# A change to a kernel

A Trainium2 kernel in Tile. Each change is traced through the code before it is run; then its result is given, and at the end why.

## The inputs

From the reference program:

~~~python
D_MODEL = 1024
BATCH = 1
SEQ = 1024
DEPTH = 1
DEC_BATCH = 8
DEC_SEQ = 16
PAST_LEN = 512
CHUNK = 64
Q_BLOCK = 128
A_HEADS = 4
A_QK_DIM = 64
A_V_DIM = 128
A_WIDTH = A_HEADS * A_V_DIM
R_HEADS = 4
R_K_DIM = 128
R_V_DIM = 128
R_WIDTH = R_HEADS * R_V_DIM
D_FF = 2816
CONV_W = 3
N_BUCKETS = 32
MAX_DISTANCE = 128
ROPE_BASE = 10000.0
EPS = 1e-6
NEG_INF = -1e30
kernel_name = 'hymba_diffattn_retnet_convffn_adaln_step'
_first_inputs = setup_inputs
_narrow_inputs = setup_inputs
~~~

The reference program's inputs, by name, type and shape:

~~~text
x_prompt: float32 [1, 1024, 1024]
x_sample: float32 [8, 16, 1024]
cache_k: float32 [1, 8, 512, 4, 128]
cache_v: float32 [1, 8, 512, 4, 128]
state_ret: float32 [1, 8, 4, 128, 128]
state_conv: float32 [1, 8, 2, 5632]
c_prompt: float32 [1, 1024]
c_sample: float32 [8, 1024]
w_ada: float32 [1, 1024, 6144]
b_ada: float32 [1, 6144]
g_mix: float32 [1, 1024]
w_in: float32 [1, 1024, 3584]
lambda_q1: float32 [1, 64]
lambda_k1: float32 [1, 64]
lambda_q2: float32 [1, 64]
lambda_k2: float32 [1, 64]
g_sub_a: float32 [1, 128]
g_sub_r: float32 [1, 128]
w_out: float32 [1, 1024, 1024]
g_ffn: float32 [1, 1024]
w_up: float32 [1, 1024, 5632]
w_conv: float32 [1, 3, 5632]
b_conv: float32 [1, 5632]
w_down: float32 [1, 2816, 1024]
rel_bias: float32 [32, 4]
g_final: float32 [1024]
~~~

## The kernel

This version passes the check below. Parts that the changes do not touch are left out, as marked.

~~~python
from contextlib import ExitStack
import concourse.bass as bass
import concourse.tile as tile
from concourse import mybir
from concourse._compat import with_exitstack
F32 = mybir.dt.float32
F32R = mybir.dt.float32r
BF16 = mybir.dt.bfloat16
ACTF = mybir.ActivationFunctionType
ALU = mybir.AluOpType
AX = mybir.AxisListType
PSUM = bass.MemoryType.PSUM
D = 1024
SEQ = 1024
# ... lines 15 to 17 left out
NT = 9
NTOK = 1152
NH = 4
DFF = 2816
NFT = DFF // 128
TS = 5
# ... lines 24 to 26 left out
U0 = 2 + SEQ
UW = 2 + SEQ + NB * (TD + 2)
YW = UW - 2
C_ID, C_J, C_J16, C_SELD, C_SEL, C_HALF, C_SUM = 0, 128, 256, 384, 512, 768, 770
C_W = 802
# ... lines 32 to 35 left out
def body(ctx: ExitStack, tc: tile.TileContext, i):
    nc = tc.nc
    V, S, G, T = nc.vector, nc.scalar, nc.gpsimd, nc.tensor
    gam = [1.0 - 2.0 ** (-5.0 - h) for h in range(NH)]
    def pool(name, bufs=1, **kw):
        return tc.tile_pool(name=name, bufs=bufs, **kw)
    def split(hi, lo, src):
        S.copy(hi, src)
        V.tensor_tensor(out=lo, in0=src, in1=hi.bitcast(F32), op=ALU.subtract)
    def mm3(out, sh, sl, mh, ml, first, last):
        T.matmul(out, lhsT=sh, rhs=mh, start=first, stop=False)
        T.matmul(out, lhsT=sh, rhs=ml, start=False, stop=False)
        T.matmul(out, lhsT=sl, rhs=mh, start=False, stop=last)
    d_qs = tc.dram_tile([128, NH, NB * 2 * TD], F32, name="d_qs")
    d_ks = tc.dram_tile([NH, 128, 128], F32, name="d_ks")
    d_r = {n: tc.dram_tile([NTOK, 512], F32, name="d_" + n) for n in ("qr", "kr", "vr", "gr")}
    d_m = tc.dram_tile([4, 128, NTOK], F32, name="d_m")
    d_x1 = tc.dram_tile([NTOK, D], F32, name="d_x1")
    d_on = tc.dram_tile([NTOK, 512], F32, name="d_on")
    d_b = tc.dram_tile([NH, 384], F32, name="d_b")
    cst = ctx.enter_context(pool("cst"))
    ident_all = cst.tile([128, C_W], F32, name="ident_all")
    ident = ident_all[:, C_ID:C_ID + 128]
    anti = ident_all[:, C_J:C_J + 128]
    anti16 = ident_all[:, C_J16:C_J16 + 128]
    seld = ident_all[:, C_SELD:C_SELD + 128]
# ... lines 62 to 64 left out
    S.activation(out=warm, in_=nhalf[:, 0:1], func=ACTF.Silu)
    cv = cst.tile([128, 242], F32, name="cv")
    cv1, cv2, cv3 = cv[:, 0:106], cv[:, 106:194], cv[:, 194:242]
    g_mix, g_ffn = cv1[:, 0:8], cv1[:, 8:16]
# ... lines 69 to 74 left out
    mA = [cst.tile([128, 8, 9], F32, name=f"mA{a}") for a in range(2)]
    mB = [cst.tile([128, 8, 9], F32, name=f"mB{a}") for a in range(2)]
    hp = ctx.enter_context(pool("h"))
    hhi = hp.tile([128, 8, NTOK], F32R, name="hhi")
    hx_st = ExitStack()
    hx = hx_st.enter_context(pool("hx")).tile([128, TS, D], F32, name="hx")
# ... lines 81 to 84 left out
    wst = ExitStack()
    aux = wst.enter_context(pool("stg", side="right"))
    wp = wst.enter_context(pool("w", side="right"))
    def w4(shape, dt, name):
        return wp.tile(shape, dt, tag="w4", bufs=6, name=name)
    psd = ctx.enter_context(pool("psd", space=PSUM))
    def dn():
        return psd.tile([128, 512], F32, tag="dn", bufs=2, name="dn")
    def tp():
        return psd.tile([128, 4, 128], F32, tag="tp", bufs=2, name="tp")
    w_in = i["w_in"]
    def xrow(t):
        return i["x_prompt"][t * 128:(t + 1) * 128, :] if t < 8 else i["x_sample"]
    def rstd_of(pl, ss, n, dim):
        r = pl.tile([128, n], F32, tag="rstd", bufs=3, name="rstd")
        V.tensor_scalar(out=r, in0=ss, scalar1=1.0 / dim, scalar2=EPS, op0=ALU.mult, op1=ALU.add)
        G.tensor_tensor(out=r, in0=r, in1=nhalf[:, 0:n], op=ALU.pow)
        return r
    def load_w(base, c, tiles=None, parts=False):
# ... lines 104 to 106 left out
        def part(q):
# ... lines 108 to 111 left out
            return lambda: split(a[q // 2][:, sl], b[q // 2][:, sl], raw)
        w_ = [(a[k // 4][:, k % 4], b[k // 4][:, k % 4]) for k in range(8)]
        if parts:
            return w_, part
        for q in range(4):
            part(q)()
        return w_
    def load_wt(base, c):
        a, b = (w4([128, 8, 128], F32R, "w") for _ in range(2))
        for q in range(2):
# ... lines 122 to 124 left out
            split(a[:, 4 * q:4 * q + 4], b[:, 4 * q:4 * q + 4], raw)
# ... lines 126 to 132 left out
    def dense(pfx, base, c, w_, rope):
        for t in range(NT):
            ps_ = dn()
            for k in range(8):
                mm3(ps_[:, 0:256], hs(hhi, k, t), hs(hlo, k, t), w_[k][0], w_[k][1], k == 0, k == 7)
# ... lines 138 to 140 left out
    def add_dense(pfx, base, c, tiles=None):
        units.append([lambda: load_w(base, c, tiles and tiles()), lambda w_: dense(pfx, base, c, w_, prog["rope"]), None])
# ... lines 143 to 147 left out
    def later(ns, fn):
        pend.append((prog["now"] + ns, fn))
    def step():
        while pend and pend[0][0] <= prog["now"]:
            pend.pop(0)[1]()
        if prog["cur"] is None:
            prefetch()
            u = units.pop(0)
# ... lines 156 to 164 left out
    def fill(ns):
# ... lines 166 to 171 left out
        while pend and pend[0][0] <= prog["now"]:
            pend.pop(0)[1]()
# ... lines 174 to 177 left out
    def drain_all():
        while units or prog["cur"]:
            step()
        while pend:
            pend.pop(0)[1]()
    def evac(pfx, c, t, ps_, rope=None):
        d = dst_of(pfx, c)(t)
        sg = aux.tile([128, 256], F32, tag="sg", bufs=3, name="sg")
        if pfx in ("qr", "kr"):
# ... lines 187 to 190 left out
                nc.sync.dma_start(cs, i["rope"][t * 128:(t + 1) * 128])
            tm = aux.tile([128, 2, 2, 64], F32, tag="rot", bufs=2, name="rot")
            pv = ps_.rearrange("p (h a d) -> p h a d", h=2, a=2)
            sb = cs[:, 1].unsqueeze(1).to_broadcast([128, 2, 64])
            V.tensor_tensor(out=sg.rearrange("p (a d) -> p a d", d=64), in0=ps_.rearrange("p (a d) -> p a d", d=64),
                            in1=cs[:, 0].unsqueeze(1).to_broadcast([128, 4, 64]), op=ALU.mult)
            V.scalar_tensor_tensor(out=tm[:, :, 0], in0=pv[:, :, 1], scalar=-1.0, in1=sb, op0=ALU.mult, op1=ALU.mult)
            V.tensor_tensor(out=tm[:, :, 1], in0=pv[:, :, 0], in1=sb, op=ALU.mult)
            G.tensor_tensor(out=sg, in0=sg, in1=tm.rearrange("p h a d -> p (h a d)"), op=ALU.add)
        elif pfx == "gr":
            S.activation(out=sg, in_=ps_, func=ACTF.Silu)
        elif t % 2:
            S.copy(sg, ps_)
        else:
            V.tensor_copy(sg, ps_)
        nc.scalar.dma_start(d, sg)
    def dst_of(pfx, c):
        if pfx == "v":
            a, b = i["v_prompt"], i["v_sample"]
            return lambda t: (a[t * 128:(t + 1) * 128, c:c + 256] if t < 8 else b[:, c:c + 256])
        d = d_r[pfx]
        return lambda t: d[t * 128:(t + 1) * 128, c:c + 256]
    def small_norm(pl, src, n, bufs=2):
        sq = pl.tile([128, n, 128], F32, tag="t2", bufs=bufs, name="sq")
        V.tensor_tensor(out=sq, in0=src, in1=src, op=ALU.mult)
        ss = pl.tile([128, n], F32, tag="ssn", bufs=2, name="ssn")
        V.tensor_reduce(out=ss, in_=sq, op=ALU.add, axis=AX.X)
        r = rstd_of(pl, ss, n, 128)
        V.tensor_tensor(out=src, in0=src, in1=r.unsqueeze(2).to_broadcast([128, n, 128]), op=ALU.mult)
# ... lines 220 to 229 stand in the diff
        rows3 = sp.tile([48, 128], F32, name="rows3")
        rws = [(rows1[0:8], i["g_mix"]), (rows1[8:16], i["g_ffn"]), (rows1[16:17], i["g_sub_a"]),
               (rows1[17:18], i["g_sub_r"]), (rows1[18:62], i["b_conv"]), (rows1[62:106], i["w_conv"][0:1]),
# ... lines 233 to 256 stand in the diff
        def c_flip():
# ... lines 258 to 264 stand in the diff
            for src, n, c0 in ((rows1, 106, 0), (rows2, 88, 106), (rows3, 48, 194)):
# ... lines 266 to 272 stand in the diff
            xt = xts[t]
            S.activation(out=xT[:, :, t * 128:(t + 1) * 128], in_=xt.rearrange("p (k f) -> p k f", f=128), func=ACTF.Square, accum_out=ssx[:, t:t + 1])
            r = rx[:, t:t + 1]
            G.tensor_scalar(out=r, in0=ssx[:, t:t + 1], scalar1=1.0 / D, scalar2=EPS, op0=ALU.mult, op1=ALU.add)
            G.tensor_tensor(out=r, in0=r, in1=nhalf[:, 0:1], op=ALU.pow)
        def x_mul(t):
            V.tensor_scalar_mul(xts[t], xts[t], rx[:, t:t + 1])
        def x_flip(t, q):
            pt = dn().rearrange("p (a b) -> p a b", a=4) if q and t < TS else tp()
            for k in range(4):
                T.transpose(pt[:, k], xts[t][:, (4 * q + k) * 128:(4 * q + k + 1) * 128], ident)
            if t in ((0, 1, 2, 4) if q else (0, 1, 3, 5, 7)):
                V.tensor_copy(xT[:, 4 * q:4 * q + 4, t * 128:(t + 1) * 128], pt)
            else:
                S.copy(xT[:, 4 * q:4 * q + 4, t * 128:(t + 1) * 128], pt)
        for t in range(TS + 1):
            if t < TS:
                x_sq(t)
                x_mul(t)
# ... lines 292 to 314 stand in the diff
            for cc in range(4):
                T.transpose(pt[:, cc], ada_sb[th][:, cc * 128:(cc + 1) * 128], ident)
            return pt.rearrange("p c (j r) -> p j c r", j=4)
        def put(dst, pv, j0):
            V.tensor_copy(dst.rearrange("p (j c) r -> p j c r", j=2), pv[:, j0:j0 + 2, :, 0:9])
        def scale1(dst, g):
            V.scalar_tensor_tensor(out=dst, in0=dst, scalar=1.0,
# ... lines 322 to 357 stand in the diff
            p1 = min(t1 * 128, SEQ)
            V.tensor_scalar(out=xk[:, t0 * 128:p1], in0=xk[:, t0 * 128:p1], scalar1=A[:, 0:1], scalar2=B[:, 0:1],
                            op0=ALU.mult, op1=ALU.add)
            if t1 == NT:
                xv = xk[:, SEQ:].rearrange("p (b t) -> p b t", t=TD)
                for m_, op in ((A, ALU.mult), (B, ALU.add)):
                    V.tensor_tensor(out=xv, in0=xv, in1=m_[:, 1:9].unsqueeze(2).to_broadcast([128, NB, TD]), op=op)
            split(*(z_[:, kt, t0 * 128:t1 * 128] for z_ in (hhi, hlo)), xk[:, t0 * 128:t1 * 128])
        def acc_k(kt, ts):
            for t in ts:
                ps_ = acc[t // 2][:, t % 2 * 256:t % 2 * 256 + 256]
                first = kt == 0 and t % 2 == 0
                T.matmul(ps_, lhsT=hs(hhi, kt, t), rhs=w0[kt][0], start=first, stop=False, skip_group_check=True)
                T.matmul(ps_, lhsT=hs(hhi, kt, t), rhs=w0[kt][1], start=False, stop=False, skip_group_check=True)
                T.matmul(ps_, lhsT=hs(hlo, kt, t), rhs=w0[kt][0], start=False, stop=(kt == 7), skip_group_check=True)
# ... lines 373 to 379 stand in the diff
            elif z_ == "x":
                x_dma(n)
            else:
# ... lines 383 to 391 stand in the diff
                x_mul(nx[0])
        def run(tok):
            z_, n = tok[0], int(tok[1:] or 0)
            if z_ == "a":
# ... lines 396 to 406 stand in the diff
                x_next()
            elif z_ == "w":
                sps[n]()
            elif z_ == "r":
                row_flip()
# ... lines 412 to 419 stand in the diff
            evac("v", 0, t, acc[t // 2][:, t % 2 * 256:t % 2 * 256 + 256])
        lv = xl(256, "lv").rearrange("p (a b) -> p a b", b=64)
        for n_, nm in enumerate(("lambda_q1", "lambda_k1", "lambda_q2", "lambda_k2")):
            src = i[nm]
            nc.sync.dma_start(lv[:, n_], bass.AP(src.tensor, src.offset, [[0, 128], [1, 64]]))
        lp = sp.tile([128, 2, 64], F32, name="lp")
        V.tensor_tensor(out=lp, in0=lv[:, 0::2], in1=lv[:, 1::2], op=ALU.mult)
        ls = sp.tile([128, 2], F32, name="ls")
        V.tensor_reduce(out=ls, in_=lp, op=ALU.add, axis=AX.X)
        S.activation(out=ls, in_=ls, func=ACTF.Exp)
        V.tensor_tensor(out=nlam, in0=ls[:, 1:2], in1=ls[:, 0:1], op=ALU.subtract)
        V.tensor_scalar_add(nlam, nlam, -LAM0)
        V.scalar_tensor_tensor(out=lamcol, in0=ident_all[:, C_HALF + 1:C_HALF + 2], scalar=nlam,
                               in1=ident_all[:, C_HALF:C_HALF + 1], op0=ALU.mult, op1=ALU.add)
        oh = xl(384, "oh")[0:32]
        rb = sp.tile([32, NH], F32, name="rb")
        nc.sync.dma_start(oh, i["onehot"])
        nc.sync.dma_start(rb, i["rel_bias"])
        pb = ps.tile([128, 512], F32, tag="pa", bufs=1, name="pb")
        T.matmul(pb[0:NH, 0:384], lhsT=rb, rhs=oh, start=True, stop=True)
        bv = sp.tile([NH, 384], F32, name="bv")
        V.tensor_copy(bv, pb[0:NH, 0:384])
        nc.sync.dma_start(d_b, bv)
        pv = ada_third(1)
        put(mB[1], pv, 2)
        pv = ada_third(2)
        put(mA[1], pv, 0)
        scale1(mA[1], g_ffn)
        wx = with_extra(sp)
# ... lines 449 to 454 left out
    man = ExitStack()
    man.enter_context(tc.manual_schedule(engines={mybir.EngineType.PE}))
    with ExitStack() as st:
        ap = st.enter_context(pool("attn"))
        nb = ap.tile([128, NH, 256], F32, name="nb")
        pva = st.enter_context(pool("psa", space=PSUM))
        def sc():
            return pva.tile([128, 1024], F32, tag="sc", bufs=2, name="sc")
        def build_nb():
            for h in range(NH):
                hk = ap.tile([128, 256], F32, tag="t2", bufs=2, name="hk")
                nc.sync.dma_start(hk, bass.AP(d_b.tensor, d_b.offset + h * 384, [[1, 128], [1, 256]]))
                p_ = tp().rearrange("p a b -> p (a b)")
                T.matmul(p_[:, 0:256], lhsT=anti, rhs=hk, start=True, stop=True)
                S.copy(nb[:, h], p_[:, 0:256])
            V.memset(nb[0:64, :, 192:256], NEG)
        kqs = {}
        def k_out(h, blk, n, kf):
            hc = h * 128
            p_ = tp()
            for t in range(3):
                T.transpose(p_[:, t], kf[:, t], ident)
# ... lines 477 to 482 left out
        def dense_t(nm, h, w_):
            a, b = w_
            kqs.setdefault(h, {})
            tl = kqs[h]
            for z_ in ("khi", "klo") if nm == "k" else ("qs",):
                tl[z_] = ap.tile([128, 2, SEQ], F32R, tag=z_, bufs=2, name=z_)
            L, H = slice(0, 64), slice(64, 128)
            for blk in range(3):
# ... lines 491 to 497 left out
                if nm == "q":
                    qs = tl["qs"]
                    for x_, z_, hf in ((L, H, 0), (H, L, 1)):
                        S.activation(out=qs[x_, hf, sl], in_=pb[x_, 0:n], func=ACTF.Copy, scale=0.125)
                        V.scalar_tensor_tensor(out=qs[z_, hf, sl], in0=pb[x_, 0:n], scalar=0.125,
                                               in1=qs[x_, hf, sl].bitcast(F32), op0=ALU.mult, op1=ALU.subtract)
                    if blk == 2:
                        st_ = aux.tile([128, NB, 2, TD], F32, tag="ss", bufs=1, name="st_")
                        G.memset(st_, 0.0)
                        for x_, hf in ((L, 0), (H, 1)):
                            S.activation(out=st_[x_, :, hf], in_=pb[x_, 256:384].rearrange("p (b t) -> p b t", t=TD),
# ... lines 509 to 512 left out
                S.copy(kf.rearrange("p a b -> p (a b)"), pb[:, 0:384])
                khi, klo = tl["khi"], tl["klo"]
                for x_, z_, hf in ((L, H, 0), (H, L, 1)):
                    S.copy(khi[x_, hf, sl], pb[x_, 0:n])
                    V.tensor_tensor(out=klo[x_, hf, sl], in0=pb[x_, 0:n], in1=khi[x_, hf, sl].bitcast(F32),
                                    op=ALU.subtract)
                    G.tensor_copy(khi[z_, hf, sl], khi[x_, hf, sl])
                    G.tensor_copy(klo[z_, hf, sl], klo[x_, hf, sl])
# ... lines 521 to 523 left out
        def add_t(nm, base, h):
            units.append([lambda: load_wt(base, h * 128), lambda w_: dense_t(nm, h, w_), None])
# ... lines 526 to 529 left out
        def scores(h, kq, qb):
            khi, klo, qs = (kq[z_] for z_ in ("khi", "klo", "qs"))
            nk = (qb + 1) * 128
            e = ap.tile([128, 2, SEQ], F32, tag="e", bufs=2, name="e")
            sm = ap.tile([128, 8], F32, tag="sm", bufs=3, name="sm")
            for hf in range(2):
                s_ = sc()
                for c in range(0, nk, 512):
                    n = min(512, nk - c)
                    for p, kk in enumerate((khi, klo)):
                        T.matmul(s_[:, c:c + n], lhsT=qs[:, hf, qb * 128:qb * 128 + 128],
                                 rhs=kk[:, hf, c:c + n], start=(p == 0), stop=(p == 1))
                lo_ = max(nk - 256, 0)
                V.tensor_tensor(out=s_[:, lo_:nk], in0=s_[:, lo_:nk],
                                in1=nb[:, h, 256 - (nk - lo_):256], op=ALU.add)
                V.tensor_reduce(out=sm[:, hf:hf + 1], in_=s_[:, 0:nk], op=ALU.max, axis=AX.X, negate=True)
                S.activation(out=e[:, hf, 0:nk], in_=s_[:, 0:nk], func=ACTF.Exp,
                             bias=sm[:, hf:hf + 1], scale=1.0, accum_out=sm[:, 2 + hf:3 + hf])
            V.reciprocal(out=sm[:, 4:6], in_=sm[:, 2:4])
            V.scalar_tensor_tensor(out=sm[:, 6:7], in0=sm[:, 2:3], scalar=sm[:, 5:6], in1=nlam,
                                   op0=ALU.mult, op1=ALU.mult)
            V.scalar_tensor_tensor(out=e[:, 0, 0:nk], in0=e[:, 1, 0:nk], scalar=sm[:, 6:7],
                                   in1=e[:, 0, 0:nk], op0=ALU.mult, op1=ALU.add)
            return e, sm
        o4s = {}
        def flip(h, vt, qb, e, sm):
            pTs = []
            for n4 in range(0, qb + 1, 4):
                m = min(4, qb + 1 - n4)
                p_ = tp()
                for n in range(m):
                    T.transpose(p_[:, n], e[:, 0, (n4 + n) * 128:(n4 + n + 1) * 128], ident)
                pT = ap.tile([128, 4, 128], F32, tag="pT", bufs=3, name="pT")
                S.copy(pT[:, 0:m], p_[:, 0:m])
                pTs.append(pT)
            return pTs
        def weighted(h, vt, qb, e, sm, pTs):
# ... lines 567 to 569 left out
            po = tp()[:, 0]
# ... lines 571 to 576 left out
        def heads_out(h, qb, o4):
            p_ = tp()
            for n in range(4):
                T.transpose(p_[:, n], o4[:, n], ident)
            om = ap.tile([128, 512], F32, tag="t2", bufs=2, name="om")
            S.activation(out=om, in_=p_.rearrange("p a b -> p (a b)"), func=ACTF.Copy, scale=g_sa)
# ... lines 583 to 586 left out
        def spare():
            return [[ap.tile([128, 8, 256], F32R, tag=z_, bufs=2, name="w")] for z_ in ("khi", "klo")]
# ... lines 589 to 600 left out
        for n_ in range(8 * NH):
            h, qb = divmod(n_, 8)
            nxt = None
            if n_ < 8 * NH - 1:
                h2, qb2 = divmod(n_ + 1, 8)
                if qb2 == 0:
                    drain(2 * h2 + 2)
                    vt = load_v(h2)
                nxt = (h2, vt, qb2) + scores(h2, kqs[h2], qb2)
            prog["lim"] = 10 if n_ >= 23 else n_ // 8 * 2 + 4
# ... lines 611 to 619 left out
    with ExitStack() as st:
        dp = st.enter_context(pool("dec"))
        pva = st.enter_context(pool("psb", space=PSUM))
# ... lines 623 to 639 left out
        def dflip(b):
            KT = dp.tile([128, NH, PAST + TD], F32, tag="KT", bufs=2, name="KT")
            kc = kcs.pop(b)
            G.tensor_copy(KT[:, :, PAST:], knT[:, :, b * TD:(b + 1) * TD])
            for h in range(NH):
                p_ = tp()
                for n in range(4):
                    T.transpose(p_[:, n], kc[:, n, h * 128:h * 128 + 128], ident)
                if h % 2:
                    S.copy(KT[:, h, 0:PAST], p_.rearrange("p a b -> p (a b)"))
# ... lines 650 to 653 left out
        def dscore(b, KT):
            s_ = pva.tile([128, 1024], F32, tag="sc", bufs=2, name="sc")
            for (c0, c1) in ((0, 512), (512, 528)):
                for h in range(NH):
                    T.matmul(s_[32 * h:32 * h + 32, c0:c1], lhsT=qbd[:, h, b].rearrange("p a t -> p (a t)"),
                             rhs=KT[:, h, c0:c1], start=True, stop=True, skip_group_check=True)
            sm = dp.tile([128, 4], F32, tag="sm", bufs=3, name="sm")
            nk = PAST + TD
            V.tensor_tensor(out=s_[:, 384:nk], in0=s_[:, 384:nk], in1=nbs, op=ALU.add)
            V.tensor_reduce(out=sm[:, 0:1], in_=s_[:, 0:nk], op=ALU.max, axis=AX.X, negate=True)
            e = dp.tile([128, nk], F32, tag="e", bufs=2, name="e")
            S.activation(out=e, in_=s_[:, 0:nk], func=ACTF.Exp, bias=sm[:, 0:1], scale=1.0, accum_out=sm[:, 1:2])
            V.reciprocal(out=sm[:, 2:3], in_=sm[:, 1:2])
            dm = dp.tile([128, 128], F32, tag="dm", bufs=1, name="dm")
            V.tensor_scalar(out=dm, in0=seld, scalar1=sm[:, 2:3], scalar2=lamcol, op0=ALU.mult, op1=ALU.mult)
            return e, dm
        def dflip2(b, e, dm):
            pT = dp.tile([128, 5, 128], F32, tag="pT", bufs=2, name="pT")
            p_ = tp()
            for n in range(4):
                T.matmul(p_[:, n], lhsT=e[:, n * 128:n * 128 + 128], rhs=dm, start=True, stop=True)
            S.copy(pT[:, 0:4], p_)
            p_ = tp()
# ... lines 677 to 679 left out
        def dout(b, pT):
# ... lines 681 to 683 left out
            vc, vn = vcs.pop(b)
            po = tp().rearrange("p a b -> p (a b)")
# ... lines 686 to 695 left out
        def dec_out(b, o4):
            p_ = tp()
            for n in range(4):
                T.transpose(p_[:, n], o4[:, n], ident)
            for n in range(4):
                S.activation(out=om[:, :, b - 3 + n],
# ... lines 702 to 706 left out
        prog["rope"] = dp.tile([128, NT, 2, 64], F32, name="rope")
# ... lines 708 to 710 left out
        p_ = tp().rearrange("p a b -> p (a b)")
# ... lines 712 to 732 left out
        nc.sync.dma_start(d_m[0:4, :, SEQ:NTOK].rearrange("h p c -> p h c"), om.rearrange("p h b t -> p h (b t)"))
    wo_st = ExitStack()
    ca = wo_st.enter_context(pool("ca"))
    woh, wol = [], []
    def load_wo(pl, hf, stage, n):
        a = pl.tile([128, 8, 512], F32R, name=f"woh{hf}")
        b = pl.tile([128, 8, 512], F32R, name=f"wol{hf}")
        for k in range(0, 8, n):
# ... lines 741 to 743 left out
            split(a[:, k:k + n], b[:, k:k + n], raw)
# ... lines 745 to 747 left out
    c1 = None
    w_up = i["w_up"]
    def up_w(ft, ss=(0, 1), rl=None):
        whl = []
        for s in ss:
# ... lines 753 to 756 left out
            c0 = s * DFF + ft * 128
# ... lines 758 to 778 left out
        S.activation(out=raw[:, 4:8], in_=p_, func=ACTF.Copy, scale=g_sr)
# ... lines 780 to 783 left out
    with ExitStack() as st:
# ... lines 785 to 791 left out
        def c4(off):
# ... lines 793 to 799 left out
        def load_t(t):
            rows = slice(t * 128, (t + 1) * 128)
            ld = {}
            for n_ in ("qr", "kr", "vr"):
                ld[n_] = rp.tile([128, NH, 128], F32, tag="ld" + n_, bufs=2, name="ld")
# ... lines 805 to 901 left out
        for n in range(NT + 1):
# ... lines 903 to 912 left out
            if n == 6:
                drain_all()
                wst.close()
                w0 = ctx.enter_context(pool("w0", side="right"))
                scT = w0.tile([128, 16, 44], F32, name="scT")
                c1 = c1_st.enter_context(pool("c1", side="right"))
# ... lines 919 to 926 left out
    with ExitStack() as st:
        c2 = cp = st.enter_context(pool("cb"))
# ... lines 929 to 976 left out
        def tail(t, xt):
# ... lines 978 to 982 left out
            hf_ = c2.tile([128, 8, 128], F32, tag="hfc", bufs=1, name="hfc")
            A, B = mA[1], mB[1]
            for q in range(2):
                p_ = ct()
                for k in range(4):
                    T.transpose(p_[:, k], xn[:, (4 * q + k) * 128:(4 * q + k + 1) * 128], ident)
                for k in range(4):
                    kk = 4 * q + k
                    if t < 8:
                        V.tensor_scalar(out=hf_[:, kk], in0=p_[:, k], scalar1=A[:, kk, 0:1], scalar2=B[:, kk, 0:1],
                                        op0=ALU.mult, op1=ALU.add)
                    else:
                        hv = hf_[:, kk].rearrange("p (b t) -> p b t", t=TD)
                        V.tensor_tensor(out=hv, in0=p_[:, k].rearrange("p (b t) -> p b t", t=TD),
                                        in1=A[:, kk, 1:9].unsqueeze(2).to_broadcast([128, NB, TD]), op=ALU.mult)
                        V.tensor_tensor(out=hv, in0=hv,
                                        in1=B[:, kk, 1:9].unsqueeze(2).to_broadcast([128, NB, TD]), op=ALU.add)
            split(hst(hhi, t), hst(hlo, t), hf_)
# ... lines 1001 to 1006 left out
        for t in range(1, NT):
            if t > 1:
                main(t, *ms[t], gt, xs[t], 0)
            if t + 1 < NT:
# ... lines 1011 to 1013 left out
                elif t + 2 < NT:
# ... lines 1015 to 1019 left out
            if t == 4:
                w_first = up_w(0, (0,), lambda: c1.tile([128, 4, 128], F32, tag="tm", bufs=2, name="raw"))
            if t + 1 == 8:
                gt = gate(1)
            tail(t - 1, xs.pop(t - 1))
            if t + 1 < NT:
                xs[t + 1] = load_x(t + 1)
        c1_st.close()
        wp = ctx.enter_context(pool("w2", side="right"))
        w_first += up_w(0, (1,))
        man.close()
        tail(NT - 1, xs.pop(NT - 1))
    wo_st.close()
    with ExitStack() as st:
        fp = st.enter_context(pool("f"))
        facc = fp.tile([128, NT, D], F32, name="facc")
        tails = fp.tile([128, 18, 44], F32, name="tails")
        gated = {}
        def up(ft, whl, hooks=None):
            kts = [s * NFT + ft for s in range(2)]
            Us, ys = [], []
            for s in range(2):
                U = fp.tile([128, UW], F32, tag="U", bufs=2, name="U")
# ... lines 1043 to 1045 left out
                Us.append(U)
            def mms(s, blk):
# ... lines 1048 to 1052 left out
                if blk < 2:
                    S.copy(U[:, 2 + blk * 384:2 + blk * 384 + 384], pb[:, 0:384])
                else:
                    S.copy(U[:, 770:1026], pb[:, 0:256])
                    S.copy(U[:, U0:].rearrange("p (b c) -> p b c", c=TD + 2)[:, :, 2:],
                           pb[:, 256:384].rearrange("p (b t) -> p b t", t=TD))
                    G.tensor_copy(tails.rearrange("p (i j) k -> p i j k", j=2)[:, :, :, kts[s]],
                                  U[:, SEQ:].rearrange("p (i c) -> p i c", c=2)[:, 0::9])
            def conv(s, j0, j1):
                U, y, kt = Us[s], ys[s], kts[s]
                V.tensor_scalar(out=y[:, j0:j1], in0=U[:, j0:j1], scalar1=wconv[0][:, kt:kt + 1],
                                scalar2=bconv[:, kt:kt + 1], op0=ALU.mult, op1=ALU.add)
                for j in (1, 2):
                    V.scalar_tensor_tensor(out=y[:, j0:j1], in0=U[:, j0 + j:j1 + j], scalar=wconv[j][:, kt:kt + 1],
                                           in1=y[:, j0:j1], op0=ALU.mult, op1=ALU.add)
                if s == 0:
                    S.activation(out=y[:, j0:j1], in_=y[:, j0:j1], func=ACTF.Silu)
            if hooks:
                gh, gl = hhi[:, 0], hlo[:, 0]
            else:
                gh = fp.tile([128, NTOK], F32R, tag="gh", bufs=2, name="gh")
                gl = fp.tile([128, NTOK], F32R, tag="gl", bufs=2, name="gl")
            def gate_split(j0, j1):
                ya, yg = ys
                V.tensor_tensor(out=ya[:, j0:j1], in0=ya[:, j0:j1], in1=yg[:, j0:j1], op=ALU.mult)
                j2 = min(j1, SEQ)
                if j0 < j2:
                    split(gh[:, j0:j2], gl[:, j0:j2], ya[:, j0:j2])
                if j1 > SEQ:
                    sv = ya[:, U0:].rearrange("p (b c) -> p b c", c=TD + 2)[:, :, 0:TD]
                    split(gh[:, SEQ:].rearrange("p (b t) -> p b t", t=TD),
                          gl[:, SEQ:].rearrange("p (b t) -> p b t", t=TD), sv)
            def new_y():
                ys.append(fp.tile([128, UW], F32, tag="y", bufs=3, name="y"))
# ... lines 1087 to 1096 left out
            else:
                new_y()
                new_y()
                for blk, r in ((2, (U0, YW)), (0, (0, 384)), (1, (384, SEQ))):
# ... lines 1101 to 1104 left out
                    hooks.pop(0)()
            gated[ft] = (gh, gl)
        def gate_f(w_):
            g_ = fp.tile([128, D], F32, tag="gtf", bufs=1, name="gtf")
            for j in (2, 3):
                p_ = tp().rearrange("p a b -> p (a b)")
                T.matmul(p_, lhsT=ident_all[32 * j:32 * j + 32, C_SEL + 128 * w_:C_SEL + 128 * w_ + 128],
                         rhs=ada_sb[2][32 * j:32 * j + 32], start=True, stop=True)
                S.copy(g_[:, (j - 2) * 512:(j - 2) * 512 + 512], p_)
# ... lines 1114 to 1119 left out
        def load_wd(ft):
            w_ = [w4([128, D], F32R, n_) for n_ in ("wgh", "wgl", "wdh", "wdl")]
            for sl in HALF:
                raw = wd_raw(ft, sl)
                split(w_[2][:, sl], w_[3][:, sl], raw)
                G.tensor_tensor(out=raw, in0=raw, in1=gtp[:, sl], op=ALU.mult)
                split(w_[0][:, sl], w_[1][:, sl], raw)
            return [[z_[:, sl] for sl in HALF] for z_ in w_]
        def load_ws(ft):
            w_ = [w4([128, D], F32R, n_) for n_ in ("wdh", "wdl")]
            for sl in HALF:
                split(w_[0][:, sl], w_[1][:, sl], wd_raw(ft, sl))
            return [None, None] + [[z_[:, sl] for sl in HALF] for z_ in w_]
        def load_wp(ft, blk):
            w_ = [[z_[:, 2 + 2 * hf:4 + 2 * hf, blk * 384:blk * 384 + 256] for hf in range(2)] for z_ in (hhi, hlo)]
            for hf, sl in enumerate(HALF):
                raw = wd_raw(ft, sl)
                G.tensor_tensor(out=raw, in0=raw, in1=gtp[:, sl], op=ALU.mult)
                split(w_[0][hf], w_[1][hf], raw.rearrange("p (a b) -> p a b", a=2))
            return w_
        def down_mm(p_, t, hf, gs, ws):
            tk = slice(t * 128, (t + 1) * 128)
            o_ = 0 if t < 8 else 2
            for n, ((gh, gl), w_) in enumerate(zip(gs, ws)):
                wh, wl = w_[o_][hf], w_[o_ + 1][hf]
                o = p_ if len(wh.shape) == 2 else p_.rearrange("p (a b) -> p a b", a=2)
                mm3(o, gh[:, tk], gl[:, tk], wh, wl, n == 0, n == len(gs) - 1)
        def add(t, hf, p_):
            V.tensor_tensor(out=facc[:, t, HALF[hf]], in0=facc[:, t, HALF[hf]], in1=p_, op=ALU.add)
        def down8(ft, w_):
            for hf in range(2):
                p_ = tp().rearrange("p a b -> p (a b)") if hf else dn()
                down_mm(p_, 8, hf, [gated[ft]], [w_])
                add(8, hf, p_)
        def down(ft):
            gs, ws = [gated.pop(ft)], [load_wd(ft)]
            for t in range(NT):
                for hf in range(2):
                    sl = slice(hf * 512, hf * 512 + 512)
                    p_ = tp().rearrange("p a b -> p (a b)") if hf else dn()
                    down_mm(p_, t, hf, gs, ws)
                    if ft == 0 and t == 8:
                        S.copy(facc[:, t, sl], p_)
                    else:
                        add(t, hf, p_)
        gtp = gate_f(0)
        whl = w_first
        for ft in range(NFT - 1):
# ... lines 1168 to 1172 left out
            elif ft <= NFT - 3:
# ... lines 1174 to 1177 left out
        w_ = load_ws(f1)
        down8(f1, w_)
# ... lines 1180 to 1185 left out
        gfin = fp.tile([128, D], F32, tag="U", bufs=2, name="gfin")
        nc.sync.dma_start(gfin, bass.AP(i["g_final"].tensor, i["g_final"].offset, [[0, 128], [1, D]]))
        gtp = gate_f(1)
        x1s = fp.tile([128, D], F32, tag="U", bufs=2, name="x1")
        nc.sync.dma_start(x1s, d_x1[SEQ:NTOK])
        tf = tails.rearrange("p a b -> p (a b)")
        sr = fp.tile([128, UW], F32, tag="y", bufs=3, name="sr")[:, 0:896].rearrange("p (n f) -> p n f", f=128)
        for n0 in (0, 4):
            p_ = tp()
            for n in range(n0, min(n0 + 4, 7)):
                w = min(792 - n * 128, 128)
                T.transpose(p_[0:w, n - n0], tf[:, n * 128:n * 128 + w], ident)
            S.copy(sr[:, n0:min(n0 + 4, 6)], p_[:, 0:min(n0 + 4, 6) - n0])
        S.copy(sr[0:24, 6], p_[0:24, 2])
# ... lines 1200 to 1206 left out
        for t in (8, 0, 1, 2, 3, 4, 5, 6, 7):
            f = facc[:, t]
            if t == 8:
                V.tensor_tensor(out=f, in0=f, in1=gtp, op=ALU.mult)
                V.tensor_tensor(out=f, in0=f, in1=x1s, op=ALU.add)
            else:
                for hf in range(2):
                    p_ = psc.tile([128, 512], F32, tag="up", bufs=4, name="pf") if hf else dn()
                    down_mm(p_, t, hf, gs, wl_)
                    add(t, hf, p_)
            y_out = i["y_prompt"][t * 128:(t + 1) * 128] if t < 8 else i["y_sample"]
            tm = fp.tile([128, D], F32, tag="y", bufs=3, name="tm")
            if t == 7:
                ss = fp.tile([128, 2], F32, tag="ss2", bufs=1, name="ss")
                for hf in range(2):
                    sl = slice(hf * 512, hf * 512 + 512)
                    S.activation(out=tm[:, sl], in_=f[:, sl], func=ACTF.Square, accum_out=ss[:, hf:hf + 1])
                G.tensor_tensor(out=ss[:, 0:1], in0=ss[:, 0:1], in1=ss[:, 1:2], op=ALU.add)
                r = rstd_of(fp, ss[:, 0:1], 1, D)
                for hf in range(2):
                    sl = slice(hf * 512, hf * 512 + 512)
                    if hf:
                        S.activation(out=f[:, sl], in_=f[:, sl], func=ACTF.Copy, scale=r)
                        V.tensor_tensor(out=f[:, sl], in0=f[:, sl], in1=gfin[:, sl], op=ALU.mult)
                    else:
                        V.scalar_tensor_tensor(out=f[:, sl], in0=f[:, sl], scalar=r, in1=gfin[:, sl],
                                               op0=ALU.mult, op1=ALU.mult)
# ... lines 1234 to 1236 left out
            S.activation(out=tm, in_=f, func=ACTF.Square, accum_out=ss)
            r = rstd_of(fp, ss, 1, D)
            V.scalar_tensor_tensor(out=f, in0=f, scalar=r, in1=gfin, op0=ALU.mult, op1=ALU.mult)
# ... lines 1240 to 1245 left out
_SHAPES = {"x_prompt": (1024, 1024), "x_sample": (128, 1024), "cache_k": (8, 512, 512), "cache_v": (8, 512, 512),
           "state_ret": (8, 4, 128, 128), "state_conv": (16, 5632), "c_prompt": (1, 1024), "c_sample": (8, 1024),
           "w_ada": (1024, 6144), "w_in": (1024, 3584), "w_out": (1024, 1024), "w_up": (1024, 5632),
           "w_conv": (3, 5632), "w_down": (2816, 1024)}
_KEEP = ["b_ada", "g_mix", "lambda_q1", "lambda_k1", "lambda_q2", "lambda_k2", "g_sub_a", "g_sub_r", "g_ffn",
         "b_conv", "rel_bias", "g_final"]
def _consts():
# ... lines 1253 to 1263 left out
    for p in range(128):
# ... lines 1265 to 1267 left out
        elif r <= NB:
# ... lines 1269 to 1271 left out
    cp[n, C_SUM + n % 32] = 1
# ... lines 1273 to 1277 left out
    for h in range(NH):
        g = 1.0 - 2.0 ** (-5.0 - h)
        dec = np.where(ii >= jj, g ** np.maximum(ii - jj, 0), 0.0) * sc
        c = slice(h * 128, h * 128 + 128)
        rp[:, R_DP:][:, c] = dec
        rp[:, R_DS:][:, c] = np.where(ii // 16 == jj // 16, dec, 0.0)
        rp[:, R_QP:][:, c] = g ** (n + 1.0)[None]
        rp[:, R_QE:][:, c] = (g ** (t16 + 1.0) * even)[None]
        rp[:, R_QO:][:, c] = (g ** (t16 + 1.0) * ~even)[None]
        rp[:, R_KP + h] = g ** (127.0 - n) * sc
        rp[:, R_KE + h] = g ** (15.0 - t16) * even * sc
        rp[:, R_KO + h] = g ** (15.0 - t16) * ~even * sc
    half = 64
    inv = (10000.0 ** (-(np.arange(half, dtype=f) / f(half)).astype(np.float64))).astype(f)
    pos = np.concatenate([np.arange(SEQ), np.tile(PAST + np.arange(TD), NB)]).astype(f)
    ang = (pos[:, None] * inv[None]).astype(np.float64)
    co, si = np.cos(ang), np.sin(ang)
    rope = np.stack([co, si], 1).astype(f)
    rel = np.arange(384) - 255
    m = np.abs(rel)
    large = 8 + (np.log(np.maximum(m, 1).astype(f) / f(8)) / f(math.log(16.0)) * f(8)).astype(np.int32)
    bucket = np.where(rel > 0, 16, 0) + np.where(m < 8, m, np.minimum(large, 15))
    oh = (np.arange(32)[:, None] == bucket[None]).astype(f)
    oh[15] -= 1
    return {"cpack": cp, "rpack": rp.astype(f), "rope": rope, "onehot": oh}
def kernel(**inputs):
    import numpy as _np
    import concourse.bacc as _bacc
# ... lines 1306 to 1312 stand in the diff
    arrays, aps = {}, {}
    for n, a in src.items():
        arrays[f"in_{n}"] = a
        aps[n] = nc.dram_tensor(f"in_{n}", a.shape, _mybir.dt.from_np(a.dtype), kind="ExternalInput").ap()
    for n, _, s in _OUTS:
        aps[n] = nc.dram_tensor(f"out_{n}", s, F32, kind="ExternalOutput").ap()
    with _tile.TileContext(nc, schedule_with_timeline_sim=True) as tc:
        body(tc, aps)
    r = _run(nc, [arrays], core_ids=[0])
    return tuple(_np.asarray(r.results[0][f"out_{n}"]).reshape(s) for n, s, _ in _OUTS)
~~~

## The check

Each version is built for the chip and then run in the instruction-level simulator with its race detector on. The run must end, and the outputs must be finite and agree with the reference within bounds. A version can fail by a data race, a semaphore race, a deadlock, NaN or inf, wrong values, a read of memory that it has not written, or a refusal by the build. The simulator fills memory that was never written with NaN and refuses most reads of bytes that still belong to an earlier tile. Tile gives a tile its slot at its first write; tiles of one tag take their slots in the order in which the code first writes them, while other ready work may be reordered; a deadlock over slots is found when the kernel is built. The race detector takes semaphore waits and drains, with what follows from them, as order. Queue order serves between TensorE's matmuls and transposes, except in the row-tile case below; on another engine it does not order a compute instruction's write after an earlier compute instruction's read, whatever the distance. It also counts as data races, when nothing orders them, two engines on one PSUM bank and 32-partition quadrant, reads included; two matmuls from different row tiles of one tiling mode into one bank and quadrant; and two Pool instructions in which different Q7 cores both read or both write the same 16 partitions, the cores being counted from each operand's start partition. A wait on an engine's compute instruction covers its earlier compute instructions. Most reads of SBUF or PSUM bytes last written under another tensor's name are refused, padding included.

## Change 1, to the kernel above

~~~diff
--- before.py
+++ after.py
@@ -220,10 +220,13 @@
     with ExitStack() as st:
         ps = st.enter_context(pool("ps0", space=PSUM))
         sp = st.enter_context(pool("start", side="right"))
-        WB = 8
+        GRP = ((0, 3), (3, 3), (6, 2))
+        def slot(name):
+            return sp.tile([128, 2 * D], F32, tag="wa", bufs=5, name=name)
         def xl(w, name):
-            return sp.tile([128, D], F32, tag="wa", bufs=WB, name=name)[:, 0:w]
-        c_sb = xl(D, "c_sb")[0:32]
+            return slot(name)[:, 0:w]
+        xT = sp.tile([128, 8, NTOK], F32, name="xT")
+        c_sb = xT[0:32, :, SEQ:]
         G.memset(c_sb, 0.0)
         rows1 = sp.tile([106, 128], F32, name="rows1")
         rows2 = sp.tile([88, 128], F32, name="rows2")
@@ -233,24 +236,41 @@
                (rows2, i["w_conv"][1:3]), (rows3, i["b_ada"])]
         xts = {}
         def x_dma(t):
-            xts[t] = hx[:, t] if t < TS else xl(D, "xl")
-            nc.sync.dma_start(xts[t], xrow(t))
-        def row_dma(n):
-            dst, src = rws[n]
-            nc.sync.dma_start(dst, src.rearrange("a (r p) -> (a r) p", p=128) if src.shape[1] > 128 else src)
-        for t in range(TS):
+            if t < TS:
+                xts[t] = hx[:, t]
+                nc.sync.dma_start(xts[t], xrow(t))
+                return
+            pair = slot("xp").rearrange("p (a d) -> p a d", a=2)
+            xts[t], xts[t + 1] = pair[:, 0], pair[:, 1]
+            if t + 1 < 8:
+                nc.sync.dma_start(pair, i["x_prompt"][t * 128:(t + 2) * 128].rearrange("(a p) d -> p a d", p=128))
+            else:
+                nc.sync.dma_start(xts[t], xrow(t))
+                nc.sync.dma_start(xts[t + 1], xrow(t + 1))
+        for n_, (dst, src) in enumerate(rws):
+            nc.scalar.dma_start(dst, src.rearrange("a (r p) -> (a r) p", p=128) if src.shape[1] > 128 else src)
+            if n_ == 1:
+                nc.scalar.dma_start(c_sb[0:1], i["c_prompt"].rearrange("a (k f) -> a k f", k=8))
+                nc.scalar.dma_start(c_sb[1:9], i["c_sample"].rearrange("a (k f) -> a k f", k=8))
+        was = {}
+        def ada_w(g):
+            k0, w = GRP[g]
+            was[g] = []
+            for s_ in range(2):
+                for q in range(2):
+                    w_ = slot("wa")[:, 0:4 * w * 128].rearrange("p (k f) -> p k f", k=4)
+                    c0 = s_ * D + k0 * 128
+                    nc.sync.dma_start(w_, i["w_ada"][q * 512:(q + 1) * 512, c0:c0 + w * 128]
+                                      .rearrange("(k p) f -> p k f", p=128))
+                    was[g].append(w_)
+        man0 = ExitStack()
+        man0.enter_context(tc.manual_schedule(engines={mybir.EngineType.PE, mybir.EngineType.SP}))
+        x_dma(0)
+        nc.sync.dma_start(ident_all, i["cpack"])
+        for t in range(1, 4):
             x_dma(t)
-            if t == 0:
-                nc.sync.dma_start(ident_all, i["cpack"])
-            if t == 1:
-                nc.sync.dma_start(c_sb[0:1], i["c_prompt"])
-                nc.sync.dma_start(c_sb[1:9], i["c_sample"])
-            if t >= 2:
-                for n in range(3):
-                    if (t - 2) * 3 + n < 8:
-                        row_dma((t - 2) * 3 + n)
-        man0 = ExitStack()
-        man0.enter_context(tc.manual_schedule(engines={mybir.EngineType.PE}))
+        ada_w(0)
+        x_dma(4)
         cT = sp.tile([128, 8, 32], F32, name="cT")
         ones = sp.tile([1, 32], F32, name="ones")
         V.memset(ones, 1.0)
@@ -258,7 +278,7 @@
             S.activation(out=c_sb, in_=c_sb, func=ACTF.Silu)
             pt = tp().rearrange("p a b -> p (a b)")[:, 0:256].rearrange("p (k r) -> p k r", k=8)
             for k in range(8):
-                T.transpose(pt[:, k], c_sb[:, k * 128:(k + 1) * 128], ident[0:32, 0:32])
+                T.transpose(pt[:, k], c_sb[:, k], ident[0:32, 0:32])
             V.tensor_copy(cT, pt)
         def row_flip():
             pr = ps.tile([128, 512], F32, tag="pa", bufs=1, name="pr")
@@ -266,7 +286,6 @@
                 T.transpose(pr[:, c0:c0 + n], src, ident[0:n, 0:n])
             V.tensor_copy(cv, pr[:, 0:242])
             V.tensor_scalar_mul(g_sa, g_sa, 1.0 - LAM0)
-        xT = sp.tile([128, 8, NTOK], F32, name="xT")
         ssx = sp.tile([128, NT], F32, name="ssx")
         rx = sp.tile([128, NT], F32, name="rx")
         def x_sq(t):
@@ -292,23 +311,20 @@
             if t:
                 x_flip(t - 1, 0)
                 x_flip(t - 1, 1)
-            if t == 3:
+            if t == 2:
                 c_flip()
         def ada_third(th):
             pa = ps.tile([128, 512], F32, tag="pa", bufs=1, name="pa")
+            brow = slot("brow")[0:1]
+            nc.sync.dma_start(brow, i["b_ada"][:, th * 2048:(th + 1) * 2048])
             for j in range(4):
-                brow = sp.tile([1, 512], F32, tag="brow", bufs=1, name="brow")
-                nc.sync.dma_start(brow, i["b_ada"][:, th * 2048 + j * 512:th * 2048 + (j + 1) * 512])
-                T.matmul(pa[32 * j:32 * j + 32], lhsT=ones, rhs=brow,
+                T.matmul(pa[32 * j:32 * j + 32], lhsT=ones, rhs=brow[:, j * 512:(j + 1) * 512],
                          start=True, stop=False, skip_group_check=True)
             for k in range(8):
-                w_ = []
-                for q in range(2):
-                    w_.append(sp.tile([128, 1024], F32, tag="wa", bufs=WB, name="wa"))
-                    c0 = th * 2048 + q * 1024
-                    nc.sync.dma_start(w_[q], i["w_ada"][k * 128:(k + 1) * 128, c0:c0 + 1024])
+                w_ = slot("wa")
+                nc.sync.dma_start(w_, i["w_ada"][k * 128:(k + 1) * 128, th * 2048:(th + 1) * 2048])
                 for j in range(4):
-                    T.matmul(pa[32 * j:32 * j + 32], lhsT=cT[:, k], rhs=w_[j // 2][:, j % 2 * 512:j % 2 * 512 + 512],
+                    T.matmul(pa[32 * j:32 * j + 32], lhsT=cT[:, k], rhs=w_[:, j * 512:(j + 1) * 512],
                              start=False, stop=(k == 7), skip_group_check=True)
             V.tensor_copy(ada_sb[th], pa)
             pt = tp()
@@ -322,36 +338,35 @@
                                    in1=g.unsqueeze(2).to_broadcast([128, 8, 9]), op0=ALU.add, op1=ALU.mult)
         w0, w0_part = load_w(VA, 0, parts=True)
         acc = [dn(), dn()] + [ps.tile([128, 512], F32, name=f"acc{a_}") for a_ in range(3)]
-        was, pas = {}, {}
-        def ada_w(kt):
-            wa = was[kt] = []
+        pas = {}
+        def ada_a(g):
+            wa, w = was.pop(g), GRP[g][1] * 128
+            pas[g] = []
             for s_ in range(2):
-                w_ = sp.tile([128, 8, 128], F32, tag="wa", bufs=WB, name="wa")
-                c0 = s_ * D + kt * 128
-                nc.sync.dma_start(w_, i["w_ada"][:, c0:c0 + 128].rearrange("(k p) f -> p k f", p=128))
-                wa.append(w_)
-        def ada_a(kt):
-            wa = was.pop(kt)
-            pa = pas[kt] = (tp().rearrange("p a b -> p (a b)") if kt < 6
-                            else ps.tile([128, 512], F32, tag="pa", bufs=1, name="pa"))
-            for s_ in range(2):
+                pa = ps.tile([128, 512], F32, tag="pa", bufs=1, name="pa") if s_ else tp().rearrange("p a b -> p (a b)")
+                pas[g].append(pa)
                 for kk in range(8):
                     j = kk % 4
-                    T.matmul(pa[32 * j:32 * j + 32, s_ * 128:s_ * 128 + 128], lhsT=cT[:, kk], rhs=wa[s_][:, kk],
+                    T.matmul(pa[32 * j:32 * j + 32, 0:w], lhsT=cT[:, kk], rhs=wa[2 * s_ + kk // 4][:, j],
                              start=(kk < 4), stop=(kk >= 4), skip_group_check=True)
-        def ada_c(kt):
-            pa = pas.pop(kt)
-            av = sp.tile([128, 256], F32, tag="av", bufs=1, name="av")
-            S.copy(av, pa[:, 0:256])
-            pt = pa[:, 256:320].rearrange("p (s r) -> p s r", s=2)
-            for s_ in range(2):
-                T.matmul(pt[:, s_], lhsT=av[:, s_ * 128:(s_ + 1) * 128], rhs=ident_all[:, C_SUM:C_SUM + 32],
-                         start=True, stop=True)
-            A, B = mA[0][:, kt], mB[0][:, kt]
-            V.tensor_scalar_add(B, pt[:, 0, 0:9], cv3[:, kt:kt + 1])
-            V.tensor_scalar(out=A, in0=pt[:, 1, 0:9], scalar1=cv3[:, 8 + kt:9 + kt], scalar2=1.0,
-                            op0=ALU.add, op1=ALU.add)
-            V.tensor_scalar_mul(A, A, g_mix[:, kt:kt + 1])
+        def ada_c(g):
+            k0, w = GRP[g]
+            pts = []
+            for s_, pa in enumerate(pas.pop(g)):
+                av = sp.tile([128, 384], F32, tag="av", bufs=2, name="av")
+                (V.tensor_copy if s_ else S.copy)(av[:, 0:w * 128], pa[:, 0:w * 128])
+                pt = pa[:, 384:384 + w * 32].rearrange("p (n r) -> p n r", r=32)
+                for n in range(w):
+                    T.matmul(pt[:, n], lhsT=av[:, n * 128:(n + 1) * 128], rhs=ident_all[:, C_SUM:C_SUM + 32],
+                             start=True, stop=True)
+                pts.append(pt)
+            def wide(col):
+                return col.unsqueeze(2).to_broadcast([128, w, 9])
+            A, B = mA[0][:, k0:k0 + w], mB[0][:, k0:k0 + w]
+            V.tensor_tensor(out=B, in0=pts[0][:, :, 0:9], in1=wide(cv3[:, k0:k0 + w]), op=ALU.add)
+            V.scalar_tensor_tensor(out=A, in0=pts[1][:, :, 0:9], scalar=1.0, in1=wide(cv3[:, 8 + k0:8 + k0 + w]),
+                                   op0=ALU.add, op1=ALU.add)
+            V.tensor_tensor(out=A, in0=A, in1=wide(g_mix[:, k0:k0 + w]), op=ALU.mult)
         def ada_h(kt, t0, t1):
             xk = xT[:, kt]
             A, B = mA[0][:, kt], mB[0][:, kt]
@@ -373,7 +388,7 @@
         hx_st.close()
         hlo = ctx.enter_context(pool("hl")).tile([128, 8, NTOK], F32R, name="hlo")
         sps = []
-        for tok in "a0 w0 a1 w1 x5 a2 w2 a3 x6 x7 a4 x8 a5 a6 a7 w3".split():
+        for tok in "w0 w1 x5 x7 a1 w2 a2 w3".split():
             z_, n = tok[0], int(tok[1:])
             if z_ == "a":
                 ada_w(n)
@@ -383,9 +398,8 @@
                 sps.append(w0_part(n))
         nx = [TS]
         def x_next():
-            if nx[0] < NT:
-                x_flip(nx[0], 0)
-                x_flip(nx[0], 1)
+            x_flip(nx[0], 0)
+            x_flip(nx[0], 1)
             nx[0] += 1
             if nx[0] < NT:
                 x_sq(nx[0])
@@ -396,11 +410,12 @@
                 ada_a(n)
             elif z_ == "c":
                 ada_c(n)
+            elif z_ == "h":
                 ada_h(n, 0, TS)
+            elif z_ == "i":
+                ada_h(n, TS, NT)
             elif z_ == "m":
                 acc_k(n, range(TS))
-            elif z_ == "h":
-                ada_h(n, TS, NT)
             elif z_ == "n":
                 acc_k(n, range(TS, NT))
             elif z_ == "x":
@@ -412,8 +427,8 @@
             elif z_ == "s":
                 x_sq(TS)
                 x_mul(TS)
-        for tok in ("w0 r a0 c0 a1 a2 w1 c1 s x m0 w2 c2 a3 m1 c3 x x a4 m2 c4 x h1 m3 a5 h0 m4 w3 "
-                    "c5 a6 h4 n0 c6 n1 a7 m5 h3 h5 h6 h2 c7 n2 n3 n4 h7 m6 n5 m7 n6 n7").split():
+        for tok in ("r a0 w0 c0 h0 s m0 h1 x m1 w1 h2 x m2 x x i0 n0 i1 n1 a1 i2 n2 c1 h3 m3 w2 h4 m4 h5 m5 "
+                    "a2 i3 n3 c2 i4 n4 w3 h6 i5 n5 m6 i6 n6 h7 m7 i7 n7").split():
             run(tok)
         man0.close()
         for t in range(NT):
@@ -1306,7 +1321,7 @@
     import concourse.tile as _tile
     from concourse import mybir as _mybir
     from concourse.bass_utils import run_bass_kernel_spmd as _run
-    nc = _bacc.Bacc("TRN2", target_bir_lowering=False, num_devices=1)
+    nc = _bacc.Bacc("TRN2", target_bir_lowering=False, num_devices=1, dynamic_dma_scratch_size=1024)
     src = {n: _np.ascontiguousarray(inputs[n]).reshape(s) for n, s in _SHAPES.items()}
     src.update({n: _np.ascontiguousarray(inputs[n]) for n in _KEEP})
     src.update(_consts())
~~~

### Trace

1. Hunks in order.
 - Start pool: tag "wa" goes from 8 slots of [128,1024] to 5 of [128,2048]. `xT` moves up, and `c_sb` becomes `xT[0:32, :, SEQ:]`.
 - `x_dma` loads tiles 5/6 and 7/8 in pairs. Row DMAs and c DMAs move to the ACT queue. `ada_w(g)` loads groups (0,3), (3,3), (6,2). The manual schedule now covers PE and SP.
 - `c_flip` transposes `c_sb[:, k]` and is called at t == 2.
 - `ada_third`: one `brow` slot and one 2048-wide weight slot per k.
 - `ada_a`/`ada_c` work per group, with one "tp" bank and one "pa" bank; "av" becomes [128,384] × 2.
 - Both token lists change, `x_next` loses its guard, and "h"/"i" become separate tokens.
 - DMA scratch is set to 1024.

2. `c_sb` inside `xT`. Shape is [32,8,128]. `G.memset(c_sb, 0.0)` writes it, then ACT-queue DMAs write rows 0 and 1..8 from sources viewed as [1,8,128] and [8,8,128]. Does anything overwrite it before `c_flip`? `x_sq(t)` writes columns t*128..t*128+127, so columns 1024..1151 only at t = 8, reached from the third `x` token. `c_flip` is traced in the first loop. The bytes carry one tensor name, so Tile sees the transposes' reads against the later Square write. Input [32,128] with a 32×32 identity gives [128,32] = `pt[:, k]`. Rows 9..31 hold Silu(0) = 0.

3. Does `xT` reach `ada_h` whole? `h` reads columns 0..639, flipped in the first loop. `i` reads 640..1151. Tokens up to `i0` hold four `x` (after h1, after h2, then two), flipping 5, 6, 7, 8. `nx` then is 9, and `if nx[0] < NT` stops the next square. The removed guard therefore never mattered. `s` does the square and multiply of tile 5 before the first `x`.

4. Slots of "wa", in first-write order: ada group 0 takes four, pair 5/6 the fifth. Pair 7/8 needs a release: the group-0 tiles free after `ada_a(0)`. On PE that stands after `r`; `r` needs row DMAs on the ACT queue, and a0 needs cT and SP loads already issued. Could the SP order close a cycle? SP runs x0, cpack, x1..x3, group 0, x4, w0, w1, pair 5/6, pair 7/8, a1, w2, a2, w3. Nothing PE needs up to a0 stands behind pair 7/8.

5. Continuing: pair 7/8 takes one group-0 slot, a1's first three take the rest, and a1's fourth waits for pair 5/6, last read by the flip of tile 6 at the second `x`. Token `a1` comes after all four `x`. Group 2's first tile takes the 7/8 slot after the flip of tile 8, and the other three need `a1` done. Token `a2` comes later. The raw load w2 stands behind a1's fourth slot and is split at token `w2`, after c1 and m3; w3 stands behind a2's loads and is used after c2. The raw tiles' own tag and depth are left out; the splits that free w0 and w1 have no dependency on a later SP load in the printed lines. No cycle is visible.

6. Are weight parts ready? Part q covers k = 2q, 2q+1. w0 precedes m0/m1, w1 precedes m2/m3, w2 precedes m4/m5, w3 precedes m6/m7. For the n tokens: n4 and n5 follow w2, n6 and n7 follow w3. Each of h0..h7, i0..i7, m0..m7, n0..n7 appears once; c0 precedes h0, c1 precedes h3, c2 precedes h6 and i6; every `m` follows its `h` and every `n` its `i`.

7. Accumulator bits. In `acc[2]`, t = 4 (start at m0) and t = 5 (no start, at n0) share a bank. m0 clears the bank's bits; m1 and m2 touch only columns 0..255, so n0's first write at columns 256..511 finds clear bits and overwrites. t = 6 and 8 start in n0; t = 7 follows t = 6. No start occurs after kt = 0. That agrees with the Trainium skill's PSUM page, where one first matmul clears the whole bank on its quadrants and later groups use disjoint columns.

8. `ada_a`, w = 3: output `pa[32j:32j+32, 0:384]`, 384 ≤ 512. kk 0..3 start, one per quadrant; kk 4..7 add. Weight index `2 * s_ + kk // 4` matches the append order s_, q; `[:, j]` is row block 4q + j. Columns are `s_ * D + k0 * 128`, shift first, then scale, as B and A expect.

9. `ada_c`: `pt = pa[:, 384:384+w*32]` ends at 480. Its matmul takes `av`, so it follows the copy out of the same bank; there is no reader while PE writes. Its start clears bits, but the raw sums have been copied already. A start at n = 1 leaves n = 0's data standing, since only bits are cleared. The ACT copy reads the tp bank and the DVE copy the pa bank. The last group uses 256 columns of av and reads just those.

10. DVE operands: `pts[..][:, :, 0:9]` is [128,w,9] in PSUM, the other input a broadcast SBUF [128,w,9]; one PSUM tensor each. (scale+1)+bias, then times g_mix, equals the removed formula. `cv` was written by `row_flip`, token `r`, first.

11. PSUM slots: "pa" has 1 buffer, used by `pr`, then groups 0, 1, 2 in turn. Each `c` precedes the next `a`. Between a and c no `x` flip asks for "tp". Banks stay dn 2 + tp 2 + pa 1 + acc 3 = 8. The dn slots go to acc after the first loop's flips.

12. `ada_third`: `brow[:, j*512:(j+1)*512]` lies within 2048; `w_[:, j*512...]` gives the same columns as the two former halves. brow frees after four matmuls, so five slots suffice. `lv` and `oh` are released by their DVE and PE readers.

13. Pair DMA: `x_prompt[640:896]` as "(a p) d -> p a d" gives tile 5 in half 0, tile 6 in half 1. For t = 7, two DMAs load row 7 and x_sample.

14. Space per partition: wa 32768 → 40960 (+8192); brow 2048 removed; av 1024 → 3072 (+2048). Growth is 8192 bytes. Scratch goes from 16 KiB, the carveout the Trainium skill's SBUF page gives, to 1024, freeing 15360 if the argument counts bytes per partition. The total cannot be formed. The scratch serves DMAs issued from GpSimd, and the printed lines issue every DMA from sync or scalar. Left-out lines might hold another.

15. Weighing. No certain fault is met. The riskiest new access is the slot chain of "wa" under SP's fixed order; it closes on `"r a0 w0 c0 h0 s m0 h1 x m1 w1 h2 x m2 x x i0 n0 i1 n1 a1"`, which frees every slot before PE needs its refill. Residual risk is the builder's handling of the small scratch or an unseen SP load forming a deadlock. The forecast is a pass.

Verdict before the run: it passes the check (chance of passing: 77 in 100).

### Result

The version passed the check. It also gave the right result on a Trainium2 chip.

## Why change 1 passed

A near version read memory that it had not written, or went out of bounds:

~~~text
RuntimeError: Attempt to read data for sbuf tensor w_236 (id: 34) accessed memory that's uninitialized
~~~

From that version to this one (the hunks that bear on the fault; 8 others are left out):

~~~diff
--- before.py
+++ after.py
@@ -428,6 +428,6 @@
                 x_sq(TS)
                 x_mul(TS)
-        for tok in ("r a0 w0 c0 h0 s m0 h1 x m1 w1 h2 x m2 x i0 x n0 i1 n1 a1 i2 n2 c1 h3 m3 h4 m4 w2 h5 m5 "
-                    "a2 i3 n3 c2 i4 n4 h6 i5 n5 w3 m6 i6 n6 h7 m7 i7 n7").split():
+        for tok in ("r a0 w0 c0 h0 s m0 h1 x m1 w1 h2 x m2 x x i0 n0 i1 n1 a1 i2 n2 c1 h3 m3 w2 h4 m4 h5 m5 "
+                    "a2 i3 n3 c2 i4 n4 w3 h6 i5 n5 m6 i6 n6 h7 m7 i7 n7").split():
             run(tok)
         man0.close()
~~~

The tightest order in this change is when each weight part is written against the matmuls that read it. `part(q)` splits into `a[q // 2][:, sl]` and `b[q // 2][:, sl]`, and `w_` is indexed `a[k // 4][:, k % 4]`. With four parts for eight k, part q serves k = 2q and 2q+1.

`acc_k(kt, ...)` reads `w0[kt]`, so token m4 needs w2 first. The token list now has `h3 m3 w2 h4 m4 h5 m5`. It also has `w3` before `m6`, `w1` before `m2` and `w0` before `m0`.

The near version had `h3 m3 h4 m4 w2 h5 m5`. There m4 read `w0[4]` before part 2 had written it, and the run stopped on a read of uninitialized sbuf tensor `w_236`. The message names no instruction. That this tensor is one of the hi or lo weight tiles is likely, since those half-tiles get k = 4, 5 only from w2.

The rule comes from the message and the check: a matmul's read of memory not yet written is refused. The code as traced issues the read first, so no dependency can make m4 follow w2.

The trace in hindsight. The forecast was right. Step 6 decided it: "w2 precedes m4/m5" is the order the near version lacked. Step 15 ranked the "wa" slot chain as riskiest, while the near run failed on the weight order that step 6 had closed. 

Step 5 rested on the left-out tag and depth of the raw weight tiles, and step 14 on a space total that could not be formed and on left-out DMA lines. The pass settles both doubts for this version: the build found room and no slot cycle, and the small scratch served. The right result on the chip was also reported.

To carry over. When a hand-ordered token list that interleaves producers and consumers is rewritten, check for each consumer index that the token writing its slice stands earlier in the list; here part q must precede the matmuls for k = 2q and 2q+1.
